# A change to a kernel

A Trainium2 kernel in raw Bass. Each change is traced through the code before it is run; then its result is given, and at the end why.

## The inputs

From the reference program:

~~~python
D_MODEL = 1024
BATCH = 1
SEQ = 512
DEPTH = 1
DEC_BATCH = 8
DEC_SEQ = 1
PAST_LEN = 2048
PAGE_SIZE = 128
MLA_HEADS = 16
Q_LORA = 384
KV_LORA = 256
NOPE_DIM = 64
ROPE_DIM = 32
V_DIM = 64
ROPE_THETA = 10000.0
Q_BLOCK = 128
SM_SCALE = 1.0 / math.sqrt(NOPE_DIM + ROPE_DIM)
SSM_EXPAND = 2
D_INNER = SSM_EXPAND * D_MODEL
SSM_HEAD_DIM = 64
SSM_HEADS = D_INNER // SSM_HEAD_DIM
SSM_GROUPS = 8
HEADS_PER_GROUP = SSM_HEADS // SSM_GROUPS
D_STATE = 128
CONV_W = 4
CONV_DIM = D_INNER + 2 * SSM_GROUPS * D_STATE
SSD_CHUNK = 128
D_FF = 4 * D_MODEL
EPS = 1e-6
IN_SPLITS = (Q_LORA, KV_LORA, ROPE_DIM, D_INNER, CONV_DIM, SSM_HEADS, D_MODEL, D_MODEL)
D_IN_PROJ = sum(IN_SPLITS)
kernel_name = "hybrid_mla_ssd_gated_decode_step"
~~~

The reference program's inputs, by name, type and shape:

~~~text
x_prompt: float32 [1, 512, 1024]
x_sample: float32 [8, 1, 1024]
cache_kv_latent: float32 [1, 160, 128, 256]
cache_k_rope: float32 [1, 160, 128, 32]
state_ssm: float32 [1, 8, 32, 64, 128]
state_conv: float32 [1, 8, 3, 4096]
page_table: int32 [8, 16]
w_in: float32 [1, 1024, 8896]
g_pre_mix: float32 [1, 1024]
g_q: float32 [1, 384]
w_uq: float32 [1, 384, 16, 96]
g_kv: float32 [1, 256]
w_uk: float32 [1, 256, 16, 64]
w_uv: float32 [1, 256, 16, 64]
w_conv: float32 [1, 4, 4096]
b_conv: float32 [1, 4096]
dt_bias: float32 [1, 32]
a_log: float32 [1, 32]
d_skip: float32 [1, 32]
g_ssm: float32 [1, 2048]
w_br_attn: float32 [1, 1024, 1024]
w_br_ssm: float32 [1, 2048, 1024]
w_out: float32 [1, 1024, 1024]
g_post_mix: float32 [1, 1024]
g_pre_mlp: float32 [1, 1024]
w_up: float32 [1, 1024, 4096]
w_down: float32 [1, 4096, 1024]
g_post_mlp: float32 [1, 1024]
~~~

## The kernel

This version passes the check below. Parts that the changes do not touch are left out, as marked.

~~~python
import numpy as np
import concourse.bass as bass
from concourse import mybir
from contextlib import ExitStack
F32 = mybir.dt.float32
F32R = mybir.dt.float32r
I32 = mybir.dt.int32
ALU = mybir.AluOpType
ACT = mybir.ActivationFunctionType
AX = mybir.AxisListType
P = 128
D_MODEL, SEQ, NB = 1024, 512, 8
T = SEQ + NB
HALF = T // 2
PAST, PAGE = 2048, 128
HEADS, Q_LORA, KV_LORA, NOPE, ROPE, V_DIM = 16, 384, 256, 64, 32, 64
# ... lines 17 to 21 left out
SM_SCALE = 1.0 / float(np.sqrt(NOPE + ROPE))
NEG = -1e30
CHUNK = 128
NCH = SEQ // CHUNK
KT = D_MODEL // P
TOKT = 65
N_PHYS = 160
PAGES = PAST // PAGE
RAWW = 3 + SEQ + 4 * NB
# ... lines 31 to 33 left out
HEAD_LIN = ["uq0", "uq1", "uk", "uv", "ql", "bB"]
TAIL_LIN = ["bc"] + [f"s{m}" for m in range(8)]
FIRST_LIN = IN_LIN
STEADY_LIN = HEAD_LIN + ["x0", "sA0", "x1", "bC", "sA1", "b", "sA2", "c", "sA3", "z0", "z1"] + TAIL_LIN
LAST_LIN = HEAD_LIN + ["sA0", "bC", "sA1", "sA2", "sA3"] + TAIL_LIN
FIRST_CH = IN_LIN
STEADY_CH = ["UQ", "UKV"] + IN_LIN + ["SA", "SB"]
# ... lines 41 to 47 stand in the diff
LIN_E = LIN_OV + 1
LIN_F = LIN_E + KT
LIN_N = LIN_F + KT
LIN_G = LIN_N + 2
LIN_H = LIN_G + 8 * 12
CH_C = len(PRE_CH)
CH_D = CH_C + len(FIRST_CH) + 7 * len(STEADY_CH) + len(LAST_CH)
CH_OV = CH_D + 2 * NB
# ... lines 56 to 63 left out
        self.index, self.slot, self.turn = index, slot, turn
    def next(self):
        return Place(self.index + 1, 1 - self.slot, self.turn + self.slot)
def fixed(n):
    return Place(n, n % 2, n // 2)
def looped(base, per, i, k):
    return Place(i * per + (base + k), (base + k) % 2, i * (per // 2) + (base + k) // 2)
# ... lines 71 to 81 left out
class Chain:
    def __init__(self, eng, sem):
        self.eng, self.sem, self.base, self.local, self.i, self.per = eng, sem, 0, 0, 0, 0
    def link(self, ins):
        self.local += 1
        ins.then_inc(self.sem, 1)
        self.eng.wait_ge(self.sem, self.i * self.per + (self.base + self.local))
    def enter(self, i, per):
        self.base += self.local
        self.local, self.i, self.per = 0, i, per
    def leave(self, trips):
        assert self.local == self.per, f"links per iteration: {self.local}, stated {self.per}"
        self.base += trips * self.per
        self.local, self.i, self.per = 0, 0, 0
SMALL = {}
ARENA = 16708
SEMAPHORES = """w_loaded0 w_loaded1 w_split w_used w_hi_done dve_chain act_chain lin_done lin_free
    x_in0 x_in1 x_in2 x_in3 consts_in ones_set pe_gate sp_gate act_gate exp_alog sq_x stat_done rstd_diag norm_val norm_hi act_ready
    dt_raw kpe_ready lat_sq sp_ln cs_ready rows_tr rows_ready kv_val kv_out kpe_out arena_free
    hist_in conv_out raw_act conv_acc conv_tanh xc_ready qbd_hi_s q_ready k_act v_act
# ... lines 102 to 109 stand in the diff
    for name, n in (("gpre", 8), ("gq", 3), ("gkv", 2), ("gssm", 16), ("gpost", 8), ("gpremlp", 8),
                    ("gpostmlp", 8), ("dskip", 16), ("dtbias", 1), ("alog", 1), ("conv", 8 * 4 * 5)):
        SMALL[name] = (at, n)
        at += n
    return at
N_SMALL = _lay_small()
def build_layer(nc, d, o):
    ctx = ExitStack()
    with ctx:
        def sb(name, shape, dt=F32):
            return ctx.enter_context(nc.sbuf_tensor(name, shape, dt))
        def sem(name):
            return ctx.enter_context(nc.semaphore(name))
        w_stage = sb("w_stage", [P, 2, 1024])
        w_hi = sb("w_hi", [P, 2, 1024], F32R)
        w_lo = sb("w_lo", [P, 2, 1024], F32R)
# ... lines 126 to 136 left out
        ident = sb("ident", [P, P])
# ... lines 138 to 140 left out
        ones = sb("ones", [P, P])
        rows = sb("rows", [P, 2, NCH, SSM_HEADS])
        cs3 = sb("cs3", [SSM_HEADS, SEQ + 16])
        csm = sb("csm", [SSM_HEADS, HPG, CHUNK])
        sdm = sb("sdm", [SSM_HEADS, HPG, 16])
        sdec = sb("sdec", [P, 2, 16])
        dtx = sb("dtx", [P, 2, NB])
        ysum = sb("ysum", [P, NB])
        qlat = sb("qlat", [P, 2, NB, HEADS])
# ... lines 150 to 157 stand in the diff
        diag_flat = sb("diag", [P, T])
        diag = diag_flat[:, :].rearrange("p (c t) -> p c t", c=8)
# ... lines 160 to 167 stand in the diff
        def part(n, pat=None, **kw):
            v = arena[:, at[0]:at[0] + n]
            at[0] += n
            assert at[0] <= ARENA, at[0]
            return v.rearrange(pat, **kw) if pat else v
        x_sb = part(KT * T, "p (k t) -> p k t", k=KT)
        sq = part(KT * T, "p (k t) -> p k t", k=KT)
        lat = part(5 * T, "p (k t) -> p k t", k=5)
        dtw = part(5 * T, "p (k t) -> p k t", k=5)
        at[0] = 0
        raw = part(4 * RAWW, "p (k t) -> p k t", k=4)
        Kt = part(2 * T, "p (h t) -> p h t", h=2)
        xc = part(4 * CONVW, "p (k t) -> p k t", k=4)
# ... lines 181 to 190 left out
        rtmp = arena[:, at[0]:at[0] + T]
        Mt = part(512, "p (h l) -> p h l", h=HPG)
        Cx = part(512, "p (h l) -> p h l", h=HPG)
        xdt = part(256)
        xdte = part(256)
        Brow = part(128)
        V = part(512, "p (c v) -> p c v", c=NCH)
        Pq = part(1024, "p (u s) -> p u s", u=2)
        PT = part(512)
        sS = part(2048, "p (t b n) -> p t b n", t=2, b=NB)
        Qt = part(2 * T, "p (h t) -> p h t", h=2)
        at[0] = 0
        kT0 = part(PAGES * 256, "p (j c) -> p j c", j=PAGES)
# ... lines 204 to 214 stand in the diff
        mix = part(KT * T, "p (k t) -> p k t", k=KT)
        sq2 = part(KT * T, "p (k t) -> p k t", k=KT)
        relu = part(2 * T + 68)[:, 68:].rearrange("p (k t) -> p k t", k=2)
        sqsum = part(T, "p (k t) -> p k t", k=1)
        lin = ctx.enter_context(nc.psum_tensor("lin", [P, 2, 2, 512], F32))
        Pb = ctx.enter_context(nc.psum_tensor("Pb", [P, 4, 512], F32))
        def small_of(name, k=0):
            a, _ = SMALL[name]
            return small[:, bass.ds(k + a, 1)] if not isinstance(k, int) else small[:, a + k:a + k + 1]
        def lin_cols(pl, lo=0, hi=P):
            return lin[lo:hi, pl.slot, :, 0:HALF]
# ... lines 226 to 234 left out
        def repeat(ap2, n):
            p_, a_ = ap2.shape
            return ap2.rearrange("p (o a) -> p o a", o=1).to_broadcast([p_, n, a_])
        S = {n: sem(n) for n in SEMAPHORES}
        block = ctx.enter_context(nc.Block())
        @block.sync
        def _(sp):
# ... lines 242 to 245 left out
            def next_chunk(n, slot):
                sp.wait_ge(S["w_split"], n - 1)
# ... lines 248 to 262 left out
            def load_keys(b, odd, latents=range(PAGES), ropes=range(PAGES)):
                lo = 64 + 32 * odd
                for j in sorted(set(latents) | set(ropes)):
                    page = sp.value_load(pages[0:1, bass.ds(b * PAGES + j, 1)], min_val=0, max_val=N_PHYS - 1)
                    if j in latents:
                        sp.dma_start((kT0, kT1)[odd][:, j, :],
                                     d["cache"][bass.ds(page, 1), :, 0:256].rearrange("a p c -> p (a c)")
                                     ).then_inc(S[f"pg_k{odd}"], 16)
                    if j in ropes:
                        sp.dma_start(ropek[lo:lo + 32, j, :],
                                     d["rope"][bass.ds(page, 1), :, :].rearrange("a p c -> p (a c)")
                                     ).then_inc(S[f"pg_k{odd}"], 16)
# ... lines 275 to 286 left out
            sp.wait_ge(S["oa_ready"], KT)
# ... lines 288 to 290 left out
            for i in range(1, NB // 2):
                for odd in range(2):
                    sp.wait_ge(S["sc_done"], i * 2 + (odd - 1))
                    sp.sem_inc(S["sp_gate"], 1)
# ... lines 295 to 298 left out
            sp.wait_ge(S["lin_free"], LIN_OV)
# ... lines 300 to 307 left out
        def _(pool):
            def split(first, last):
                for i in range(0, (last - first) // 2):
                    for j in range(2):
                        slot = (first + j) % 2
                        pool.wait_ge(S["w_hi_done"], i * 2 + (first + j + 1))
                        pool.tensor_tensor(w_lo[:, slot, :], w_stage[:, slot, :], w_hi[:, slot, :].bitcast(F32),
                                           ALU.subtract).then_inc(S["w_split"], 1)
            split(0, CH_G)
            pool.wait_ge(S["n_stat"], 1)
            for k in range(KT):
# ... lines 319 to 321 left out
                else:
                    pool.wait_ge(S["x2_sum"], k)
                    pool.tensor_tensor(sqsum[:, 0, :], sqsum[:, 0, :], sq2[:, k, :], ALU.add).then_inc(S["x2_sum"], 1)
            split(CH_G, N_CHUNKS)
        @block.tensor
        def _(pe):
            def free_slot(pl):
                if not isinstance(pl.index, int) or pl.index >= 2:
                    pe.wait_ge(S["lin_free"], pl.index - 1)
# ... lines 331 to 355 stand in the diff
            def mid_rhs(a, n):
                return [(mid_hi[:, k, :], mid_lo[:, k, :]) for k in range(a, a + n)]
            def statistics(out, src, n):
                for c in range(8):
                    for k in range(n):
                        mm = pe.matmul(out[:, c:c + 1], src[:, k, TOKT * c:TOKT * (c + 1)], ones[:, 0:1],
                                       start=(k == 0), stop=(k == n - 1))
                return mm
            def broadcast_stat(pl):
                free_slot(pl)
                for hf in range(2):
                    mm = pe.matmul(lin[:, pl.slot, hf, 0:HALF], ones[0:TOKT, :], diag[0:TOKT, 4 * hf:4 * hf + 4, :],
                                   start=True, stop=True)
                mm.then_inc(S["lin_done"], 1)
            K8 = [k * P for k in range(KT)]
# ... lines 371 to 373 left out
            statistics(Pb[0:TOKT, 2, 0:8], sq, 2).then_inc(S["stat_done"], 1)
# ... lines 375 to 381 left out
            for c in range(NCH):
                tr = pe.transpose(Pb[:, 3, 128 + 32 * c:160 + 32 * c], dtw[0:32, 0, CHUNK * c:CHUNK * (c + 1)],
                                  ident[0:32, 0:32])
            tr.then_inc(S["rows_tr"], 1)
            pe.wait_ge(S["lat_sq"], 3)
            statistics(Pb[0:TOKT, 2, 8:16], sq[:, 0:3, :], 3).then_inc(S["stat_done"], 1)
            pe.wait_ge(S["lat_sq"], 5)
            statistics(Pb[0:TOKT, 0, 0:8], sq[:, 3:5, :], 2).then_inc(S["stat_done"], 1)
# ... lines 390 to 393 left out
            def group(i):
# ... lines 395 to 412 left out
                def transposes(u):
                    q, pb = u % 4, u % 2
                    pe.wait_ge(S["prob_ready"], g * 8 + (u + 1))
                    for j in range(q + 1):
                        tr = pe.transpose(Pb[:, 2, j * P:(j + 1) * P], Pq[:, pb, j * P:(j + 1) * P], ident[:, :])
                    tr.then_inc(S["pt_done"], 1)
                def values(u):
                    h, q, pb = u // 4, u % 4, u % 2
                    pe.wait_ge(S["pt_ready"], g * 8 + (u + 1))
                    for j in range(q + 1):
                        mm = pe.matmul(Pb[64 * h:64 * h + 64, pb, 0:P], V[:, j, 64 * h:64 * h + 64],
                                       PT[:, j * P:(j + 1) * P], start=(j == 0), stop=(j == q))
                    mm.then_inc(S["pv_done"], 1)
# ... lines 426 to 447 left out
                for h in range(2):
                    linear(c_lin(i, f"uq{h}"), c_chunk(i, "UQ"), [k * 256 + h * P for k in range(3)], mid_rhs(0, 3),
                           opens=(h == 0))
                ch = c_chunk(i, "UKV")
# ... lines 452 to 454 left out
                for c in range(NCH):
                    for k in range(2):
# ... lines 457 to 460 left out
                        for n, (x, w) in enumerate(((a, wh), (a, wl), (b, wh))):
                            mm = pe.matmul(lin[:, pl.slot, 0, c * P:(c + 1) * P], x, w,
                                           start=(k == 0 and n == 0), stop=(k == 1 and n == 2))
                mm.then_inc(S["lin_done"], 1)
                pl = c_lin(i, "ql")
                free_slot(pl)
                pe.wait_ge(S["lin_free"], c_lin(i, "uq1").index + 1)
                for k in range(2):
                    out = lin[:, pl.slot, 0, 16 * k:16 * k + 16]
                    for n, (w, r) in enumerate(((w_hi, qbd_hi), (w_hi, qbd_lo), (w_lo, qbd_hi))):
                        mm = pe.matmul(out, w[:, ch.slot, 256 + k * P:384 + k * P], r[:, :],
                                       start=(n == 0), stop=(n == 2))
                mm.then_inc(S["lin_done"], 1)
# ... lines 474 to 477 left out
                def on_all(name, k):
                    pl = c_lin(i, name)
                    free_slot(pl)
                    for b in range(NB):
                        mm = pe.matmul(lin[:, pl.slot, b // 4, (b % 4) * P:(b % 4 + 1) * P],
                                       xc[:, k, SAMP0 + 4 * b:SAMP0 + 4 * b + 1].to_broadcast([P, P]), ident[:, :],
                                       start=True, stop=True)
                    mm.then_inc(S["lin_done"], 1)
                on_all("bB", 2)
                pe.wait_ge(S["q_ready"], g * 2 + 2)
                pe.wait_ge(S["lin_free"], c_lin(i, "uv").index + 1)
# ... lines 489 to 511 left out
                statistics(Pb[0:TOKT, 2, 0:8], sqg, 2).then_inc(S["g_stat"], 1)
                pe.wait_ge(S["g_diag"], g + 1)
                broadcast_stat(c_lin(i, "bc"))
                for m in range(8):
                    linear(c_lin(i, f"s{m}"), c_chunk(i, "SA" if m < 4 else "SB"),
                           [(m % 4) * P, 512 + (m % 4) * P], mid_rhs(5, 2), opens=(m % 4 == 0),
                           rhs_ready=(S["g_ready"], g * 2) if m == 0 else None)
            group(0)
            for i in range(1, GROUPS):
# ... lines 521 to 578 stand in the diff
            for pr in range(8):
                ch = fixed(CH_OV + pr // 4)
                if pr % 4 == 0:
                    pe.wait_ge(S["w_split"], ch.index + 1)
                for k in range(2):
                    off = (pr % 4) * 256 + k * P
                    view = [x[:, k * P:(k + 1) * P].rearrange("p (b h) -> p b h", b=NB)[:, :, 2 * pr:2 * pr + 2]
                            for x in (olat_hi, olat_lo)]
                    for n, (w, r) in enumerate(((w_hi, view[0]), (w_hi, view[1]), (w_lo, view[0]))):
                        mm = pe.matmul(lin[:, pl.slot, 0, 16 * pr:16 * pr + 16], w[:, ch.slot, off:off + P], r,
                                       start=(k == 0 and n == 0), stop=(k == 1 and n == 2))
                        if pr % 4 == 0 and k == 0 and n == 0:
                            open_chunk(ch, mm)
            mm.then_inc(S["lin_done"], 1)
            pe.wait_ge(S["oa_ready"], KT)
            pe.wait_ge(S["ov_ready"], 2)
# ... lines 595 to 597 left out
            pe.wait_ge(S["mg_ready"], KT)
# ... lines 599 to 602 left out
            statistics(Pb[0:TOKT, 0, 0:8], sqsum, 1).then_inc(S["n_stat"], 1)
# ... lines 604 to 606 left out
            statistics(Pb[0:TOKT, 0, 8:16], sqsum, 1).then_inc(S["n_stat"], 1)
# ... lines 608 to 628 left out
            statistics(Pb[0:TOKT, 0, 0:8], sqsum, 1).then_inc(S["n_stat"], 1)
# ... lines 630 to 632 left out
        def _(act):
            chain = Chain(act, S["act_chain"])
            def done(pl):
                act.wait_ge(S["lin_done"], pl.index + 1)
            def round_chunk(ch):
                act.wait_ge(S[f"w_loaded{ch.slot}"], ch.turn * 16 + 16)
                if not (isinstance(ch.index, int) and ch.index < 2):
                    act.wait_ge(S["w_used"], ch.index - 1)
                act.activation(w_hi[:, ch.slot, :], w_stage[:, ch.slot, :], ACT.Copy).then_inc(S["w_hi_done"], 1)
# ... lines 642 to 646 left out
            act.activation(ahead[:, :], small_of("alog")[0:32, :], ACT.Exp).then_inc(S["exp_alog"], 1)
            round_chunk(fixed(0))
            for k in range(KT):
                act.wait_ge(S["norm_val"], k + 1)
                act.activation(act_hi[:, k, :], sq[:, k, :], ACT.Copy).then_inc(S["norm_hi"], 1)
            round_chunk(fixed(1))
            done(fixed(1))
            act.activation(cols(dtw[0:32, 0, :]), lin_cols(fixed(1), 0, 32), ACT.Identity,
                           bias=small_of("dtbias")[0:32, :]).then_inc(S["dt_raw"], 1)
# ... lines 656 to 674 left out
            def group(i):
# ... lines 676 to 733 left out
                def exponent(u):
                    q, pb = u % 4, u % 2
                    act.wait_ge(S["max_bias"], g * 8 + (u + 1))
                    act.activation(Pq[:, pb, 0:(q + 1) * P], Pb[:, pb, 0:(q + 1) * P], ACT.Exp,
                                   bias=sm[:, 2 + pb:3 + pb], scale=SM_SCALE, accum_out=sm[:, 4 + pb:5 + pb]
# ... lines 739 to 758 left out
                def weights_out(u):
                    q = u % 4
                    act.wait_ge(S["pt_done"], g * 8 + (u + 1))
                    act.activation(PT[:, 0:(q + 1) * P], Pb[:, 2, 0:(q + 1) * P], ACT.Copy).then_inc(S["pt_ready"], 1)
                def output_out(u):
                    h, q, pb = u // 4, u % 4, u % 2
                    act.wait_ge(S["pv_done"], g * 8 + (u + 1))
                    act.activation(at_g(o_attn[64 * h:64 * h + 64], g)[:, q * P:(q + 1) * P],
                                   Pb[64 * h:64 * h + 64, pb, 0:P], ACT.Copy).then_inc(S["o_ready"], 1)
                for c in range(NCH):
# ... lines 769 to 773 left out
                    act.activation(Brow[:, :], lin[:, pl.slot, 1, 256:384], ACT.Copy).then_inc(S["a_row"], 1)
# ... lines 775 to 778 left out
                    act.activation(seg[:, :, :], seg[:, :, :], ACT.Exp).then_inc(S["a_exp"], 1)
# ... lines 780 to 807 left out
                for t in range(2):
                    act.wait_ge(S["g_val"], g * 2 + (t + 1))
                    act.activation(mid_hi[:, 5 + t, :], yT[:, t, :], ACT.Copy).then_inc(S["g_hi"], 1)
# ... lines 811 to 820 left out
            def load_rows(b, first, last):
                for j in range(first, last):
                    page = act.value_load(pages[0:1, bass.ds(b * PAGES + j, 1)], min_val=0, max_val=N_PHYS - 1)
                    act.dma_start(kr[:, j, :], d["cache"][bass.ds(page, 1), :, 256:512].rearrange("a p c -> p (a c)")
                                  ).then_inc(S["pg_r"], 16)
            for k in range(KT):
                act.wait_ge(S["lin_done"], LIN_D)
                act.activation(mid_hi[:, k, 0:SEQ], o_attn[:, k, :], ACT.Copy).then_inc(S["oa_hi"], 1)
            act.wait_ge(S["groups_over"], 3)
            for n in ("st_out0", "st_out1", "state_out", "conv_out"):
                act.wait_ge(S[n], 16 * GROUPS)
            act.wait_ge(S["kpe_out"], 16)
            for j in range(PAGES // 2):
# ... lines 834 to 866 stand in the diff
            round_chunk(fixed(CH_E))
            done(fixed(LIN_OV))
            for h in range(2):
                src = lin[64 * h:64 * h + 64, LIN_OV % 2, 0, 0:128].rearrange("p (k b h) -> p k b h", k=8, h=2)
                act.activation(mid_hi[64 * h:64 * h + 64, :, SEQ:T], src[:, :, :, h], ACT.Copy).then_inc(S["ov_hi"], 1)
            for i in range(0, KT // 2):
                for j in range(2):
                    round_chunk(looped(CH_E, 2, i, j + 1))
                    act.wait_ge(S["mg_val"], i * 2 + (j + 1))
                    act.activation(at_g(act_hi, i * 2 + j), etmp[:, j, :], ACT.Copy).then_inc(S["mg_hi"], 1)
            for i in range(0, KT // 2):
                for j in range(2):
                    pl = looped(LIN_F, 2, i, j)
# ... lines 880 to 885 left out
            for k in range(KT):
                act.wait_ge(S["h_val"], k + 1)
                act.activation(act_hi[:, k, :], mix[:, k, :], ACT.Copy).then_inc(S["h_hi"], 1)
            def up(lin_at, ch_at, blk_slot):
                for j in range(4):
# ... lines 891 to 894 left out
                    act.wait_ge(S["lin_free"], pl.index + 1)
# ... lines 896 to 909 left out
            for k in range(KT):
                if k % 2 == 0 and k < 6:
                    round_chunk(fixed(ca + 9 + k // 2))
                act.wait_ge(S["lin_free"], LIN_H - KT + k + 1)
                act.activation(sq2[:, k, :], acc[:, k, :], ACT.Square).then_inc(S["acc_sq"], 1)
        @block.vector
        def _(dve):
            chain = Chain(dve, S["dve_chain"])
            link = chain.link
            def done(pl):
                dve.wait_ge(S["lin_done"], pl.index + 1)
# ... lines 921 to 931 left out
            def normed(n, src, gain, pl, val, hi_of, lo_of, s_val, s_hi, s_ready, base):
                done(pl)
                def low(k):
                    dve.wait_ge(s_hi, base + k + 1)
                    dve.tensor_tensor(lo_of(k), val(k), hi_of(k).bitcast(F32), ALU.subtract).then_inc(s_ready, 1)
                for k in range(n):
                    dve.scalar_tensor_tensor(cols(val(k)), cols(src(k)), gain(k), lin_cols(pl), ALU.mult, ALU.mult
                                             ).then_inc(s_val, 1)
                    if k:
                        low(k - 1)
                low(n - 1)
                dve.nop().then_inc(S["lin_free"], 1)
# ... lines 944 to 949 stand in the diff
                a, n = SMALL[name]
                link(dve.tensor_scalar(small[:, a:a + n], small[:, a:a + n], 0.5, None, ALU.mult))
            dve.wait_ge(S["exp_alog"], 1)
            link(dve.tensor_scalar(ahead[:, :], ahead[:, :], -1.0, None, ALU.mult))
            for k in range(1, 4):
                dve.wait_ge(S["sq_x"], k + 1)
                add = dve.tensor_tensor(sq[:, 0:2, :], sq[:, 0:2, :], sq[:, 2 * k:2 * k + 2, :], ALU.add)
                if k < 3:
                    link(add)
            add.then_inc(S["x_sum"], 1)
            dve.wait_ge(S["stat_done"], 1)
            inverse_rms(Pb[0:TOKT, 2, 0:8], 1.0 / D_MODEL, S["rstd_diag"])
# ... lines 962 to 964 left out
            def softplus():
# ... lines 966 to 978 left out
                for c in range(NCH):
                    last = dve.tensor_tensor_scan(cs3[:, CHUNK * c:CHUNK * (c + 1)], m_[:, 0:CHUNK],
                                                  u_[:, CHUNK * c:CHUNK * (c + 1)], 0.0, ALU.mult, ALU.add)
                last.then_inc(S["cs_ready"], 1)
# ... lines 983 to 988 left out
            dve.tensor_copy(kpe_s[64:96, :], Kt[64:96, 0, SEQ:T]).then_inc(S["lin_free"], 1)
            for k in range(5):
                done(fixed(2 + k))
                dve.wait_ge(S["lat_sq"], k + 1)
                dve.tensor_copy(cols(lat[:, k, :]), lin_cols(fixed(2 + k))).then_inc(S["lin_free"], 1)
# ... lines 994 to 1013 left out
            def group(i):
# ... lines 1015 to 1017 left out
                def raw_samples(k):
                    if has_in:
# ... lines 1020 to 1024 left out
                        dve.tensor_copy(raw[:, k, SAMP0 + 3:RAWW:4], lin[:, pl.slot, 1, HALF - NB:HALF]
                                        ).then_inc(S["lin_free"], 1)
# ... lines 1027 to 1139 left out
                dve.tensor_copy(cols(Kt[0:64, 1, :]), lin_cols(pl, 64, 128)).then_inc(S["lin_free"], 1)
# ... lines 1141 to 1164 left out
                for t in range(2):
                    link(dve.tensor_tensor(sT[:, :, :], bB, spread(dtx[:, t, :], STATE), ALU.mult))
                    dve.tensor_tensor(sS[:, t], sS[:, t], sT[:, :, :], ALU.add).then_inc(S["st_new"], 1)
                    dve.wait_ge(S["st_new"], g * 2 + (t + 1))
                dve.nop().then_inc(S["lin_free"], 1)
                raw_samples(0)
                row_max(0)
                def sample_y(t):
# ... lines 1173 to 1178 left out
                    if t == 1:
                        dve.nop().then_inc(S["lin_free"], 1)
# ... lines 1181 to 1218 left out
                dve.nop().then_inc(S["lin_free"], 1)
# ... lines 1220 to 1223 left out
                for m in range(8):
                    pl = c_lin(i, f"s{m}")
                    done(pl)
                    dve.tensor_tensor(cols(acc[:, m, :]), cols(acc[:, m, :]), lin_cols(pl), ALU.add
                                      ).then_inc(S["lin_free"], 1)
# ... lines 1229 to 1234 left out
            group(0)
            for i in range(1, GROUPS):
                group(i)
            group(GROUPS)
            dve.drain().then_inc(S["groups_over"], 1)
            for k in range(KT):
                dve.wait_ge(S["oa_hi"], k + 1)
# ... lines 1242 to 1302 stand in the diff
            for h in range(2):
                dve.wait_ge(S["ov_hi"], h + 1)
                src = lin[64 * h:64 * h + 64, LIN_OV % 2, 0, 0:128].rearrange("p (k b h) -> p k b h", k=8, h=2)
                dve.tensor_tensor(mid_lo[64 * h:64 * h + 64, :, SEQ:T], src[:, :, :, h],
                                  mid_hi[64 * h:64 * h + 64, :, SEQ:T].bitcast(F32), ALU.subtract
                                  ).then_inc(S["ov_ready"], 1)
            dve.wait_ge(S["ov_ready"], 2)
            dve.nop().then_inc(S["lin_free"], 1)
            for i in range(0, KT // 2):
                for j in range(2):
                    pl = looped(LIN_E, 2, i, j)
                    m = i * 2 + j
                    done(pl)
                    dve.scalar_tensor_tensor(cols(etmp[:, j, :]), cols(at_g(sga, m)), 1.0, lin_cols(pl),
                                             ALU.add, ALU.mult).then_inc(S["lin_free"], 1)
                    dve.wait_ge(S["lin_free"], pl.index + 1)
                    dve.tensor_tensor(etmp[:, j, :], etmp[:, j, :], at_g(acc, m), ALU.add).then_inc(S["mg_val"], 1)
                    dve.wait_ge(S["mg_hi"], i * 2 + (j + 1))
                    dve.tensor_tensor(at_g(act_lo, m), etmp[:, j, :], at_g(act_hi, m).bitcast(F32), ALU.subtract
                                      ).then_inc(S["mg_ready"], 1)
            dve.memset(acc[:, :, :], 0.0)
            link(dve.memset(sqsum[:, 0, :], 0.0))
            for i in range(0, KT // 2):
                for j in range(2):
                    pl = looped(LIN_F, 2, i, j)
                    dve.wait_ge(S["mix_sq"], i * 2 + (j + 1))
                    dve.tensor_copy(cols(at_g(mix, i * 2 + j)), lin_cols(pl)).then_inc(S["lin_free"], 1)
# ... lines 1330 to 1337 left out
            for k in range(KT):
                link(dve.scalar_tensor_tensor(cols(mix[:, k, :]), cols(mix[:, k, :]), small_of("gpost", k),
                                              lin_cols(pl), ALU.mult, ALU.mult))
                dve.tensor_tensor(x2[:, k, :], x2[:, k, :], mix[:, k, :], ALU.add).then_inc(S["x2_val"], 1)
            dve.nop().then_inc(S["lin_free"], 1)
# ... lines 1343 to 1346 left out
            def up(lin_at, blk_slot, blk):
                for j in range(4):
                    pl = lin_at(j)
                    dve.wait_ge(S["relu_a"], blk * 4 + (j + 1))
                    dve.tensor_tensor(cols(relu[:, j % 2, :]), lin_cols(pl), cols(relu[:, j % 2, :]), ALU.mult
                                      ).then_inc(S["lin_free"], 1)
# ... lines 1353 to 1364 left out
            def down(lin_at, last=False):
                for m in range(8):
                    pl = lin_at(m)
                    done(pl)
                    dve.tensor_tensor(cols(acc[:, m, :]), cols(acc[:, m, :]), lin_cols(pl), ALU.add
                                      ).then_inc(S["lin_free"], 1)
# ... lines 1371 to 1397 left out
def weight_stream(w_in, w_uq, w_uk, w_uv, w_br_attn, w_br_ssm, w_out, w_up, w_down):
# ... lines 1399 to 1402 left out
    def put(*parts):
        at = 0
# ... lines 1405 to 1464 left out
def lay_out(x):
# ... lines 1466 to 1470 left out
    ch = {"x0": 0, "x1": P}
# ... lines 1472 to 1479 left out
    for name, (at, n) in SMALL.items():
# ... lines 1481 to 1484 left out
    at, n = SMALL["conv"]
# ... lines 1486 to 1536 left out
~~~

## The check

Each version is built for the chip and then run in the instruction-level simulator with its race detector on. The run must end, and the outputs must be finite and agree with the reference within bounds. A version can fail by a data race, a semaphore race, a deadlock, NaN or inf, wrong values, a read of memory that it has not written, or a refusal by the build. The simulator fills memory that was never written with NaN and refuses most reads of bytes that still belong to an earlier tile.

## Change 1, to the kernel above

~~~diff
--- before.py
+++ after.py
@@ -41,7 +41,7 @@
 LAST_CH = ["UQ", "UKV", "SA", "SB"]
 PRE_LIN = ["bcx", "misc", "q0", "q1", "q2", "kv0", "kv1", "bcq", "bckv"]
 PRE_CH = ["misc", "q0", "q1", "q2", "kv0", "kv1"]
-ROW_LIN = ["SN", "ga", "PT", "gb", "OL", "OT"]
+ROW_LIN = ["SN", "ga", "gb"]
 LIN_C = len(PRE_LIN)
 LIN_D = LIN_C + len(FIRST_LIN) + 7 * len(STEADY_LIN) + len(LAST_LIN)
 LIN_OV = LIN_D + NB * len(ROW_LIN)
@@ -102,8 +102,8 @@
     sdm_ready sdec_mm st_in0 st_in1 st_new st_out0 st_out1 scores max_bias exp_done prob_ready
     pt_done pt_ready pv_done o_ready csm_ready a_row a_seg a_exp b_ready y_done state_ready state_out
     yg_ready sqg_ready g_stat g_diag g_val g_hi g_ready z_tanh groups_over
-    oa_hi oa_ready pg_k0 pg_k1 pg_r qb_ready sc_done s_bias s_exp  pn_ready ga_tanh gb_tanh
-    olat_hi_s olat_ready ov_hi ov_ready mg_val mg_hi mg_ready
+    oa_hi oa_ready pg_k0 pg_k1 pg_r qb_ready sc_done s_bias s_exp  ga_tanh gb_tanh
+    bias_row top_row m_row m_col s_own s_mix p_tr p_row o_lat o_row o_sum o_done olat_hi_s olat_ready ov_hi ov_ready mg_val mg_hi mg_ready
     x_sum mix_sum x2_sum acc_sum mix_sq x_again n_stat n_diag x2_val x2_sq h_val h_hi h_ready relu_a f_hi f_ready acc_sq y_val y_out""".split()
 def _lay_small():
     at = 0
@@ -150,8 +150,8 @@
         qpe_s = sb("qpe_s", [P, NB, HEADS])
         kpe_s = sb("kpe_s", [P, NB])
         ckv_s = sb("ckv_s", [P, 2, NB])
-        qlb = sb("qlb", [P, 2, HEADS])
-        qpb = sb("qpb", [P, HEADS])
+        qlb = sb("qlb", [P, 2, 32])
+        qpb = sb("qpb", [P, 32])
         olat = sb("olat", [P, 2, NB, HEADS])
         pages = sb("pages", [1, NB * PAGES], I32)
         st = sb("st", [P, 3, 8])
@@ -160,8 +160,6 @@
         snb = sb("snb", [P, 3])
         sm = sb("sm", [P, 8])
         sms = sb("sms", [P, 8])
-        pnd = sb("pnd", [16, 16])
-        pnb = sb("pnb", [P, 16])
         ahead = sb("ahead", [SSM_HEADS, 1])
         arena = sb("arena", [P, ARENA])
         at = [0]
@@ -204,11 +202,18 @@
         kT1 = o_attn[:, :, :].rearrange("p k t -> p (k t)").rearrange("p (j c) -> p j c", j=PAGES)
         kr = part(PAGES * 256, "p (j c) -> p j c", j=PAGES)
         ropek = part(PAGES * PAGE, "p (j t) -> p j t", j=PAGES)
-        Pexp = part(PAST + 4)
-        PTs = part(256, "p (j h) -> p j h", j=PAGES)
+        Pexp = part(PAST // 4)
+        PTs = part(512, "p (i c) -> p i c", i=4)
+        ol_sb = part(256)
+        own_head = part(HEADS)
+        mix_w = part(HEADS)
+        sum_w = part(HEADS)
+        rl = part(HEADS)
+        pnb = part(HEADS)
+        srow = part(256)
+        at[0] = ARENA - KT * T
         sga = part(KT * T, "p (k t) -> p k t", k=KT)
         tg = diag_flat
-        ol_sb = diag_flat[0:16, 0:256]
         at[0] = 0
         x2 = part(KT * T, "p (k t) -> p k t", k=KT)
         etmp = arena[:, at[0]:at[0] + 2 * T].rearrange("p (k t) -> p k t", k=2)
@@ -331,25 +336,34 @@
             def open_chunk(ch, first_matmul):
                 if not isinstance(ch.index, int) or ch.index >= 1:
                     first_matmul.then_inc(S["w_used"], 1)
-            def linear(pl, ch, offs, rhs, opens=True, between=None, rhs_ready=None):
+            def linear(pl, ch, offs, rhs, opens=True, between=None, rhs_ready=None, at_turn=None):
                 if opens:
-                    pe.wait_ge(S["w_split"], ch.index + 1)
+                    pe.wait_ge(S["w_hi_done"], ch.index + 1)
                 free_slot(pl)
                 n = len(offs)
-                first = True
-                for k, (off, (rh, rl)) in enumerate(zip(offs, rhs)):
-                    if between and k == 3 * n // 4:
-                        between()
-                    if rhs_ready:
-                        pe.wait_ge(rhs_ready[0], rhs_ready[1] + (k + 1))
-                    for w, r, p in ((w_hi, rh, 0), (w_hi, rl, 1), (w_lo, rh, 2)):
+                def passes(k, of):
+                    off, (rh, rl) = offs[k], rhs[k]
+                    for w, r, p in of:
+                        r = (rh, rl)[r]
                         for hf in range(2):
                             mm = pe.matmul(lin[:, pl.slot, hf, 0:HALF], w[:, ch.slot, off:off + P],
                                            r[:, hf * HALF:(hf + 1) * HALF],
                                            start=(k == 0 and p == 0), stop=(k == n - 1 and p == 2))
-                            if first and opens:
+                            if opens and k == 0 and p == 0 and hf == 0:
                                 open_chunk(ch, mm)
-                            first = False
+                    return mm
+                for k in range(n):
+                    if at_turn and k in at_turn:
+                        at_turn[k]()
+                    if rhs_ready:
+                        pe.wait_ge(rhs_ready[0], rhs_ready[1] + (k + 1))
+                    passes(k, ((w_hi, 0, 0), (w_hi, 1, 1)))
+                if opens:
+                    pe.wait_ge(S["w_split"], ch.index + 1)
+                if between:
+                    between()
+                for k in range(n):
+                    mm = passes(k, ((w_lo, 0, 2),))
                 mm.then_inc(S["lin_done"], 1)
             def act_rhs(n=KT):
                 return [(act_hi[:, k, :], act_lo[:, k, :]) for k in range(n)]
@@ -521,58 +535,70 @@
                 group(i)
             group(GROUPS)
             pe.drain().then_inc(S["groups_over"], 1)
-            per = len(ROW_LIN)
-            def row(i, odd):
-                b = i * 2 + odd
+            def row_lin(b, name):
+                return fixed(LIN_D + b * len(ROW_LIN) + ROW_LIN.index(name))
+            def row_scores(b):
+                odd, bank = b % 2, b % 2
                 lo = 64 + 32 * odd
-                def pl_of(name):
-                    return looped(LIN_D, 2 * per, i, odd * per + ROW_LIN.index(name))
                 pe.wait_ge(S["qb_ready"], b + 1)
-                pl = pl_of("SN")
+                pl = row_lin(b, "SN")
                 free_slot(pl)
                 for k in range(2):
-                    pe.matmul(lin[0:16, pl.slot, 0, 0:1], qlb[:, k, :], snb[:, k:k + 1], start=(k == 0), stop=False)
-                pe.matmul(lin[0:16, pl.slot, 0, 0:1], qpb[lo:lo + 32, :], snb[lo:lo + 32, 2:3], start=False, stop=True
+                    pe.matmul(lin[0:1, pl.slot, 0, 0:32], snb[:, k:k + 1], qlb[:, k, :], start=(k == 0), stop=False)
+                pe.matmul(lin[0:1, pl.slot, 0, 0:32], snb[lo:lo + 32, 2:3], qpb[lo:lo + 32, :], start=False, stop=True
                           ).then_inc(S["lin_done"], 1)
-                pe.wait_ge(S[f"pg_k{odd}"], i * (32 * PAGES) + 32 * PAGES)
+                pe.wait_ge(S[f"pg_k{odd}"], (b // 2 + 1) * (32 * PAGES))
+                if b >= 2:
+                    pe.wait_ge(S["s_exp"], b - 1)
+                for k in range(2):
+                    for n in range(4):
+                        pe.matmul(Pb[32 * n:32 * n + 32, bank, :], qlb[:, k, :],
+                                  (kT0, kT1)[odd][:, 4 * n:4 * n + 4, k * P:(k + 1) * P], start=(k == 0), stop=False)
                 for n in range(4):
-                    for k in range(2):
-                        pe.matmul(Pb[0:16, n, :], qlb[:, k, :], (kT0, kT1)[odd][:, 4 * n:4 * n + 4, k * P:(k + 1) * P],
-                                  start=(k == 0), stop=False)
-                    mm = pe.matmul(Pb[0:16, n, :], qpb[lo:lo + 32, :], ropek[lo:lo + 32, 4 * n:4 * n + 4, :],
-                                   start=False, stop=True)
+                    mm = pe.matmul(Pb[32 * n:32 * n + 32, bank, :], qpb[lo:lo + 32, :],
+                                   ropek[lo:lo + 32, 4 * n:4 * n + 4, :], start=False, stop=True)
                 mm.then_inc(S["sc_done"], 1)
-                linear(pl_of("ga"), looped(CH_D, 4, i, 2 * odd), K8, act_rhs())
-                pl = pl_of("PT")
-                free_slot(pl)
+            def row_tops(b):
+                pe.wait_ge(S["s_bias"], b + 1)
+                pe.matmul(lin[0:1, row_lin(b, "SN").slot, 1, 0:P], sms[:, 0:1], ident[:, :], start=True, stop=True
+                          ).then_inc(S["top_row"], 1)
+            def row_spread(b):
+                pe.wait_ge(S["m_row"], b + 1)
+                pe.matmul(lin[:, row_lin(b, "SN").slot, 1, P:P + 1], srow[0:1, 0:P], ones[0:1, 0:1], start=True, stop=True
+                          ).then_inc(S["m_col"], 1)
                 pe.wait_ge(S["s_exp"], b + 1)
-                pe.sem_inc(S["pe_gate"], 1)
-                for j in range(PAGES):
-                    tr = pe.transpose(lin[:, pl.slot, 0, 16 * j:16 * j + 16], Pexp[0:16, j * P:(j + 1) * P],
-                                      ident[0:16, 0:16])
-                tr.then_inc(S["lin_done"], 1)
-                linear(pl_of("gb"), looped(CH_D, 4, i, 2 * odd + 1), K8, act_rhs())
-                pl = pl_of("OL")
-                free_slot(pl)
-                pe.wait_ge(S["lin_free"], pl_of("PT").index + 1)
-                pe.wait_ge(S["pg_r"], b * (16 * PAGES) + 16 * PAGES)
-                for j in range(PAGES):
-                    mm = pe.matmul(lin[0:16, pl.slot, 0, 0:256], PTs[:, j, :], kr[:, j, :],
-                                   start=(j == 0), stop=(j == PAGES - 1))
-                mm.then_inc(S["lin_done"], 1)
-                pl = pl_of("OT")
-                free_slot(pl)
-                pe.wait_ge(S["pn_ready"], b + 1)
-                pe.matmul(lin[:, pl.slot, 1, 0:16], ones[0:16, :], pnd[:, :], start=True, stop=True)
-                pe.wait_ge(S["lin_free"], pl_of("OL").index + 1)
-                pe.sem_inc(S["pe_gate"], 1)
+                for i in range(4):
+                    tr = pe.transpose(Pb[:, 2, i * P:(i + 1) * P], Pexp[:, i * P:(i + 1) * P], ident[:, :])
+                tr.then_inc(S["p_tr"], 1)
+            def row_values(b):
+                pe.wait_ge(S["p_row"], b + 1)
+                pe.wait_ge(S["pg_r"], (b + 1) * (16 * PAGES))
+                if b:
+                    pe.wait_ge(S["o_done"], b)
+                for i in range(4):
+                    for n in range(4):
+                        mm = pe.matmul(Pb[32 * n:32 * n + 32, 3, 0:256], PTs[:, i, 32 * n:32 * n + 32],
+                                       kr[:, 4 * n + i, :], start=(i == 0), stop=(i == 3))
+                mm.then_inc(S["o_lat"], 1)
+            def row_merge(b):
+                pe.wait_ge(S["lin_free"], row_lin(b, "SN").index + 1)
+                pe.wait_ge(S["s_own"], b + 1)
+                pe.wait_ge(S["o_row"], b + 1)
+                pe.matmul(Pb[:, 3, 288:304], ones[:, :], sum_w, start=True, stop=False)
+                pe.matmul(Pb[:, 3, 288:304], ones[0:1, :], srow[0:1, 192:208], start=False, stop=True)
+                pe.matmul(Pb[:, 3, 304:320], ones[0:1, :], srow[0:1, 192:208], start=True, stop=True)
                 for k in range(2):
-                    tr = pe.transpose(lin[:, pl.slot, 0, 16 * k:16 * k + 16], ol_sb[:, k * P:(k + 1) * P],
-                                      ident[0:16, 0:16])
-                tr.then_inc(S["lin_done"], 1)
-            for i in range(0, NB // 2):
-                for odd in range(2):
-                    row(i, odd)
+                    mm = pe.matmul(Pb[:, 3, 256 + 16 * k:272 + 16 * k], ol_sb[:, k * P:(k + 1) * P], mix_w,
+                                   start=True, stop=True)
+                mm.then_inc(S["o_sum"], 1)
+            for b in range(NB):
+                row_scores(b)
+                if b:
+                    row_merge(b - 1)
+                linear(row_lin(b, "ga"), fixed(CH_D + 2 * b), K8, act_rhs(),
+                       at_turn={3: lambda: row_tops(b), 7: lambda: row_spread(b)})
+                linear(row_lin(b, "gb"), fixed(CH_D + 2 * b + 1), K8, act_rhs(), between=lambda: row_values(b))
+            row_merge(NB - 1)
             pl = fixed(LIN_OV)
             free_slot(pl)
             pe.wait_ge(S["olat_ready"], 1)
@@ -834,33 +860,36 @@
                 page = act.value_load(pages[0:1, j:j + 1], min_val=0, max_val=N_PHYS - 1)
                 act.dma_start(ropek[64:96, j, :], d["rope"][bass.ds(page, 1), :, :].rearrange("a p c -> p (a c)")
                               ).then_inc(S["pg_k0"], 16)
-            load_rows(0, 0, 12)
-            round_chunk(fixed(CH_D + 1))
-            per = len(ROW_LIN)
+            load_rows(0, 0, PAGES)
             def row(b, last):
                 def pl_of(name):
-                    return looped(LIN_D, per, b, ROW_LIN.index(name))
+                    return fixed(LIN_D + b * len(ROW_LIN) + ROW_LIN.index(name))
                 act.wait_ge(S["s_bias"], b + 1)
-                act.activation(Pexp[0:16, 0:PAST], Pb[0:16, :, :].rearrange("p a b -> p (a b)"), ACT.Exp,
-                               bias=sms[0:16, 2:3], scale=SM_SCALE, accum_out=sms[0:16, 3:4])
-                act.activation(Pexp[0:16, PAST:PAST + 1], Pexp[0:16, PAST:PAST + 1], ACT.Exp,
-                               bias=sms[0:16, 2:3], scale=SM_SCALE).then_inc(S["s_exp"], 1)
+                act.activation(Pexp[:, :], Pb[:, b % 2, :], ACT.Exp, bias=sms[:, 1:2], scale=SM_SCALE,
+                               accum_out=sms[:, 3:4]).then_inc(S["s_exp"], 1)
+                round_chunk(fixed(CH_D + 2 * b + 1))
+                act.wait_ge(S["m_col"], b + 1)
+                act.activation(sms[:, 4:5], lin[:, pl_of("SN").slot, 1, P:P + 1], ACT.Exp, bias=sms[:, 2:3],
+                               scale=-SM_SCALE).then_inc(S["s_mix"], 1)
+                act.wait_ge(S["bias_row"], b + 1)
+                act.activation(srow[0:1, 192:224], srow[0:1, 160:192], ACT.Exp, scale=SM_SCALE).then_inc(S["s_own"], 1)
+                act.wait_ge(S["p_tr"], b + 1)
+                act.activation(PTs[:, :, :], Pb[:, 2, :].rearrange("p (i c) -> p i c", i=4), ACT.Copy
+                               ).then_inc(S["p_row"], 1)
                 done(pl_of("ga"))
                 act.activation(cols(at_g(sga, b)), lin_cols(pl_of("ga")), ACT.Tanh, scale=0.5
                                ).then_inc(S["ga_tanh"], 1)
-                load_rows(b, 12, PAGES)
+                round_chunk(fixed(CH_D + 2 * b + 2))
+                if not last:
+                    act.wait_ge(S["o_lat"], b + 1)
+                    act.sem_inc(S["act_gate"], 1)
+                    load_rows(b + 1, 0, PAGES)
                 done(pl_of("gb"))
                 act.activation(cols(tg[:, :]), lin_cols(pl_of("gb")), ACT.Tanh, scale=0.5).then_inc(S["gb_tanh"], 1)
-                round_chunk(looped(CH_D, 2, b, 2))
-                if not last:
-                    act.wait_ge(S["lin_done"], pl_of("OL").index + 1)
-                    act.sem_inc(S["act_gate"], 1)
-                    load_rows(b + 1, 0, 12)
-                    round_chunk(looped(CH_D, 2, b, 3))
             for b in range(0, NB - 1):
                 row(b, False)
             row(NB - 1, True)
-            act.wait_ge(S["lin_free"], LIN_OV)
+            act.wait_ge(S["o_done"], NB)
             act.activation(olat_hi[:, :], olat[:, :, :, :].rearrange("p k b h -> p (k b h)"), ACT.Copy
                            ).then_inc(S["olat_hi_s"], 1)
             round_chunk(fixed(CH_OV + 1))
@@ -944,6 +973,8 @@
             dve.memset(ones[:, :], 1.0).then_inc(S["ones_set"], 1)
             dve.memset(qbd_hi[:, :].bitcast(F32), 0.0)
             dve.memset(qbd_lo[:, :].bitcast(F32), 0.0)
+            dve.memset(qlb[:, :, :], 0.0)
+            dve.memset(qpb[:, :], 0.0)
             dve.memset(acc[:, :, :], 0.0)
             dve.wait_ge(S["consts_in"], 16 * 6)
             for name in ("conv", "gssm", "gpost"):
@@ -1242,61 +1273,59 @@
                 dve.tensor_tensor(mid_lo[:, k, 0:SEQ], o_attn[:, k, :], mid_hi[:, k, 0:SEQ].bitcast(F32), ALU.subtract
                                   ).then_inc(S["oa_ready"], 1)
             dve.wait_ge(S["groups_over"], 3)
-            per = len(ROW_LIN)
-            def queries(i, odd):
-                lo = 64 + 32 * odd
-                one = bass.ds(i * 2 + odd, 1)
-                dve.tensor_copy(qlb[:, :, :], qlat[:, :, one, :].rearrange("p k o h -> p k (o h)"))
-                dve.tensor_copy(qpb[lo:lo + 32, :], qpe_s[64:96, one, :].rearrange("p o h -> p (o h)"))
-                dve.tensor_copy(snb[:, 0:2], ckv_s[:, :, one].rearrange("p k o -> p (k o)"))
-                dve.tensor_copy(snb[lo:lo + 32, 2:3], kpe_s[64:96, one]).then_inc(S["qb_ready"], 1)
-            def row(i, odd, last=False):
-                b = i * 2 + odd
-                one = bass.ds(b, 1)
+            def queries(b):
+                lo = 64 + 32 * (b % 2)
+                dve.tensor_copy(qlb[:, :, 0:HEADS], qlat[:, :, b, :])
+                dve.tensor_copy(qpb[lo:lo + 32, 0:HEADS], qpe_s[64:96, b, :])
+                dve.tensor_copy(snb[:, 0:2], ckv_s[:, :, b])
+                dve.tensor_copy(snb[lo:lo + 32, 2:3], kpe_s[64:96, b:b + 1]).then_inc(S["qb_ready"], 1)
+            def row_out(b):
+                dve.wait_ge(S["o_sum"], b + 1)
+                link(dve.reciprocal(rl, Pb[:, 3, 288:304]))
+                link(dve.tensor_tensor(pnb, Pb[:, 3, 304:320], rl, ALU.mult))
+                for k in range(2):
+                    link(dve.tensor_tensor(olat[:, k, b, :], Pb[:, 3, 256 + 16 * k:272 + 16 * k], rl, ALU.mult))
+                    ol = dve.scalar_tensor_tensor(olat[:, k, b, :], pnb, ckv_s[:, k, b:b + 1], olat[:, k, b, :],
+                                                  ALU.mult, ALU.add)
+                ol.then_inc(S["o_done"], 1)
+            def row(b):
                 def pl_of(name):
-                    return looped(LIN_D, 2 * per, i, odd * per + ROW_LIN.index(name))
+                    return fixed(LIN_D + b * len(ROW_LIN) + ROW_LIN.index(name))
                 dve.wait_ge(S["sc_done"], b + 1)
-                link(dve.reduce_max(sms[0:16, 0:1], Pb[0:16, :, :].rearrange("p a b -> p (a b)"), AX.X))
-                pl = pl_of("SN")
-                done(pl)
-                link(dve.tensor_tensor(sms[0:16, 1:2], lin[0:16, pl.slot, 0, 0:1], sms[0:16, 0:1], ALU.max))
-                dve.tensor_copy(Pexp[0:16, PAST:PAST + 1], lin[0:16, pl.slot, 0, 0:1]).then_inc(S["lin_free"], 1)
-                dve.tensor_scalar(sms[0:16, 2:3], sms[0:16, 1:2], -SM_SCALE, None, ALU.mult).then_inc(S["s_bias"], 1)
-                dve.wait_ge(S["s_exp"], b + 1)
-                link(dve.tensor_tensor(sms[0:16, 4:5], sms[0:16, 3:4], Pexp[0:16, PAST:PAST + 1], ALU.add))
-                link(dve.reciprocal(sms[0:16, 5:6], sms[0:16, 4:5]))
-                dve.tensor_scalar(pnd[:, :], ident[0:16, 0:16], Pexp[0:16, PAST:PAST + 1], sms[0:16, 5:6],
-                                  ALU.mult, ALU.mult).then_inc(S["pn_ready"], 1)
+                link(dve.reduce_max(sms[:, 0:1], Pb[:, b % 2, :], AX.X))
+                dve.tensor_scalar(sms[:, 2:3], sms[:, 0:1], SM_SCALE, None, ALU.mult)
+                dve.tensor_scalar(sms[:, 1:2], sms[:, 0:1], -SM_SCALE, None, ALU.mult).then_inc(S["s_bias"], 1)
+                if b < NB - 1:
+                    queries(b + 1)
+                if b:
+                    row_out(b - 1)
+                slot = pl_of("SN").slot
+                dve.wait_ge(S["top_row"], b + 1)
+                link(dve.reduce_max(srow[0:1, 128:160], lin[0:1, slot, 1, 0:P].rearrange("p (n h) -> p h n", n=4), AX.X))
+                dve.tensor_tensor(srow[0:1, 0:P].rearrange("p (n h) -> p n h", n=4),
+                                  repeat(lin[0:1, slot, 0, 0:32], 4), repeat(srow[0:1, 128:160], 4), ALU.max
+                                  ).then_inc(S["m_row"], 1)
+                dve.wait_ge(S["m_row"], b + 1)
+                dve.tensor_tensor(srow[0:1, 160:192], lin[0:1, slot, 0, 0:32], srow[0:1, 0:32], ALU.subtract
+                                  ).then_inc(S["bias_row"], 1)
+                dve.wait_ge(S["s_mix"], b + 1)
+                dve.tensor_scalar(mix_w, own_head, sms[:, 4:5], None, ALU.mult)
+                dve.tensor_scalar(sum_w, own_head, sms[:, 4:5], sms[:, 3:4], ALU.mult, ALU.mult
+                                  ).then_inc(S["lin_free"], 1)
+                dve.wait_ge(S["lin_free"], pl_of("SN").index + 1)
                 dve.wait_ge(S["ga_tanh"], b + 1)
                 dve.nop().then_inc(S["lin_free"], 1)
-                if not last:
-                    queries(i + odd, 1 - odd)
-                pl = pl_of("PT")
-                done(pl)
-                dve.tensor_copy(PTs[:, :, :], lin[:, pl.slot, 0, 0:256].rearrange("p (j h) -> p j h", j=PAGES)
-                                ).then_inc(S["lin_free"], 1)
+                dve.wait_ge(S["o_lat"], b + 1)
+                dve.tensor_copy(ol_sb, Pb[:, 3, 0:256]).then_inc(S["o_row"], 1)
                 dve.wait_ge(S["gb_tanh"], b + 1)
                 dve.scalar_tensor_tensor(at_g(acc, b), tg[:, :], 1.0, at_g(acc, b), ALU.add, ALU.mult
                                          ).then_inc(S["lin_free"], 1)
-                pl = pl_of("OL")
-                done(pl)
-                dve.wait_ge(S["lin_free"], pl_of("gb").index + 1)
-                dve.tensor_scalar(ol_sb, lin[0:16, pl.slot, 0, 0:256], sms[0:16, 5:6], None, ALU.mult
-                                  ).then_inc(S["lin_free"], 1)
-                pl = pl_of("OT")
-                done(pl)
-                link(dve.tensor_copy(pnb[:, :], lin[:, pl.slot, 1, 0:16]))
-                for k in range(2):
-                    ol = dve.scalar_tensor_tensor(olat[:, k, one, :].rearrange("p o h -> p (o h)"), pnb[:, :],
-                                                  ckv_s[:, k, one], lin[:, pl.slot, 0, 16 * k:16 * k + 16],
-                                                  ALU.mult, ALU.add)
-                ol.then_inc(S["lin_free"], 1)
-            queries(0, 0)
-            for i in range(0, NB // 2 - 1):
-                for odd in range(2):
-                    row(i, odd)
-            row(NB // 2 - 1, 0)
-            row(NB // 2 - 1, 1, last=True)
+            for n in range(4):
+                link(dve.tensor_copy(own_head[32 * n:32 * n + 32, :], ident[32 * n:32 * n + 32, 32 * n:32 * n + HEADS]))
+            queries(0)
+            for b in range(NB):
+                row(b)
+            row_out(NB - 1)
             dve.wait_ge(S["olat_hi_s"], 1)
             dve.tensor_tensor(olat_lo[:, :], olat[:, :, :, :].rearrange("p k b h -> p (k b h)"),
                               olat_hi[:, :].bitcast(F32), ALU.subtract).then_inc(S["olat_ready"], 1)
~~~

### Trace

1. Hunks in order.
- `ROW_LIN` shrinks to SN, ga, gb: `LIN_OV = LIN_D + 24`.
- Semaphores: `pn_ready` goes; twelve are added (`bias_row` to `o_done`).
- `qlb`, `qpb` widen to 32 columns; `pnd`, `pnb` tensors go.
- Arena: `Pexp` 512, `PTs` 512, `ol_sb` 256, five 16-wide parts, `srow` 256; `sga` moves to the arena's end.
- `linear`: hi passes after `w_hi_done`, lo passes after `w_split`; hooks `at_turn`, `between`.
- PE rows: scores in `Pb` bank b%2 over four quadrants, transposes in bank 2, values and merge in bank 3, small matmuls in the SN slot of `lin`.
- ACT rows: exps, `PTs` copy, moved `round_chunk` and `load_rows`.
- DVE: memsets of `qlb`, `qpb`; new `queries`, `row`, `row_out`, `own_head`.

2. Arena. `kT0` 4096 + `kr` 4096 + `ropek` 2048 = 10240; plus 512 + 512 + 256 + 80 + 256 = 11856. `sga` starts at 16708 − 4160 = 12548. No overlap. `own_head` is written after `dve.wait_ge(S["groups_over"], 3)`.

3. Counts and slots. Per row `lin_done` gets SN, ga, gb; `lin_free` gets the `sum_w` op, the `nop` after `ga_tanh`, the `acc` op: three each. With three places per row, SN(b) and gb(b) share a slot, ga(b) and SN(b+1) the other. `free_slot(gb(b))` waits `lin_free >= index(SN)+1`, raised by `sum_w` after `s_mix`, so after ACT's read of `lin[:, slot, 1, P:P+1]` and after DVE's `bias_row` read. `free_slot(SN(b+1))` needs the `nop` after `ga_tanh`. Both hold.

4. `linear` accumulation. `start` is set only at k == 0, p == 0 for each `hf` bank; the rest accumulate. The hook matmuls and transposes go to the other slot (`row_tops`, `row_spread`) or to `Pb` banks 2 and 3, so no `first_mm` clears an open group's bank. `w_used` for chunk n fires on the first matmul of chunk n, behind all passes of chunk n−1; the Trainium skill (TensorE: Matmul & The Clock Gate) states that matmuls complete in program order. `round_chunk(n+1)` therefore overwrites a finished slot. The row for chunk CH_D+2b+1 needs `w_used >= CH_D+2b`, given by ga(b)'s first matmul, which waits on nothing later in ACT's stream. The `w_hi_done` wait of gb(b) is met, and gb(b+1)'s likewise.

5. Deadlock walk, row 0. PE at k=3 waits `s_bias` 1: DVE gives it after `sc_done` 1. PE at k=7 waits `m_row` 1: DVE gives it after `top_row`. PE waits `s_exp` 1, then gives `p_tr`. ACT runs `m_col`, `bias_row`, `p_tr`, `done(ga)`. In gb, `row_values` waits `p_row` 1 and `pg_r >= 256`, sixteen loads at 16 each. ACT waits `o_lat` before `load_rows(1)` overwrites `kr`. Row 1: `row_merge(0)` precedes ga(1), so `o_sum` 1 is there when DVE reaches `row_out(0)`. Last row: `row_merge(7)`, `row_out(7)`, `o_done` 8 = NB. No cycle among the printed lines; SP's lines 295 to 298 are left out.

6. `sms` across rows. DVE rewrites columns 0 to 2 after `sc_done` b+2. Earlier readers: ACT's column 1 and 2 reads precede `s_mix` b+1, waited on by DVE; PE's `row_tops` read precedes `top_row`. ACT rewrites columns 3 and 4 after `s_bias` b+2, which follows `dve.wait_ge(S["lin_free"], pl_of("SN").index + 1)`. `row_tops` reads column 0, linked before `s_bias`. Closed.

7. `srow`, `Pexp`, `PTs`. `srow[192:224]` is rewritten by ACT after `bias_row` b+2, which follows `top_row` b+2, a matmul issued after `row_merge(b)`. `Pexp` is rewritten after `s_bias` b+2, behind `sc_done` b+2, behind the transposes of row b. `PTs` is rewritten after `p_tr` b+2, behind `row_values(b)`. Bank 2 is rewritten after `p_row` b+1 was waited on in `row_values(b)`. All ordered.

8. PSUM banks. Bank 3: the `ol_sb` copy follows `o_lat`; the merge follows `o_row`; `row_values(b)` waits `o_done >= b`. SN slot bank 1: DVE's `reduce_max` is linked before `m_row`, which PE waits on before writing column P; ACT reads it after `m_col`, while DVE's `bias_row` op reads bank 0. Score banks: DVE's max precedes `s_bias`, ACT's exp follows it, and reuse waits `s_exp >= b-1`. DVE reads SN's `lin[0:1, slot, 0, 0:32]` without `done`, but after `top_row`, a later matmul. In the merge, a second `start=True` in bank 3 clears bits only, after the first group ended. In the scores, each quadrant gets its own `start`, and quadrants are independent.

9. Values. Columns 16 to 31 of `qlb`, `qpb` are zero, so rows 16 to 31 of each quadrant score 0, exp gives 1, and `own_head` is 0 there. Every value is finite. `PTs[:, i, 32n:32n+32]` holds page 4n+i, matching `kr[:, 4 * n + i, :]`. The mix weight is exp(scale·(m_q − m)), with m the maximum over quadrants and the new token. Numerator, denominator and `pnb` agree with the softmax.

10. `queries(b+1)` overwrites `qlb` after `sc_done` b+1, so PE's reads of row b are complete. The memsets lie many linked ops earlier.

11. `row_out`, neighbours on DVE. The sequence is: link(reciprocal), link(`pnb`), link(mult into `olat[:, 0, b]`), stt on `olat[:, 0, b]` unlinked, link(mult into `olat[:, 1, b]`), stt on `olat[:, 1, b]` with `o_done`. Each stt reads what the linked op before it wrote; the slices differ between k. The k=0 stt is followed by a link whose wait DVE passes before `o_done`. Does the next `row_out` rewrite `rl`, `pnb` under a pending read? Linked ops of `row` lie between rows. For the last pair, `row_out(6)` runs inside `row(7)`, whose links and self-waits come before `row_out(7)`. `mix_w`/`sum_w` are rewritten after `o_sum` b+1 was waited on in `row_out`; `ol_sb` likewise. No unordered pair.

12. ACT neighbours. The exp into `Pexp` rewrites `sms[:, 3:4]`; DVE reads it after `s_mix`, a later ACT op on a strict FIFO queue. `tg` is rewritten after `done(gb(b+1))`, whose `free_slot` needs `lin_free` past gb(b)'s `acc` op.

13. Semaphores. ACT issues `round_chunk` for CH_D+1 to CH_D+16 = CH_OV, in order, as before. `lin_free` has one incrementer, DVE, in order.

14. Operands. The Trainium skill (TensorE: Matmul & The Clock Gate) allows tile positions at 0/32/64/96 matching the start partitions: outputs at 32n and rope rows at 64 or 96 comply. The SN group mixes a 128-row and a 32-row tile in one bank as before the change; the merge adds a 1-row tile at row 0 beside a full tile, not two row tiles of one mode. Each DVE op has at most one PSUM input; SBUF inputs start at partition 0. The `lin` slot read through `repeat` steps 0 inside one partition.

15. Weighing. No fault certain on every schedule was found. The riskiest new access is the shared bank 3, closed by `pe.wait_ge(S["o_done"], b)` and `o_row`; next comes the SN slot read, closed by `top_row`. The forecast is a pass, with a race report on a transitively ordered access as the main risk.

Verdict before the run: it passes the check (chance of passing: 66 in 100).

### Result

The version passed the check. It also gave the right result on a Trainium2 chip.

## Why change 1 passed

A near version failed with a data race:

~~~text
PsumBankConflict: PSUM bank conflict (core 0): PE WRITE(Pb) and the earlier DVE READ(Pb) both use PSUM bank 7, partitions 0-31, and nothing orders them: the earlier instruction is DVE instruction #1399 and engine PE is only synchronized with DVE instructions through #1398.
Prior Instruction I-21620 : DVE TensorCopy wait:S[o_lat]>=1 out=[dt.float32@arena_set+11264:[[16708, 128], [1, 256]]] in=[dt.float32@Pb_set+1536:[[2048, 128], [1, 256]]]  update:S[o_row]++1
[cut]
~~~

From that version to this one:

~~~diff
--- before.py
+++ after.py
@@ -584,8 +584,8 @@
                 pe.wait_ge(S["lin_free"], row_lin(b, "SN").index + 1)
                 pe.wait_ge(S["s_own"], b + 1)
+                pe.wait_ge(S["o_row"], b + 1)
                 pe.matmul(Pb[:, 3, 288:304], ones[:, :], sum_w, start=True, stop=False)
                 pe.matmul(Pb[:, 3, 288:304], ones[0:1, :], srow[0:1, 192:208], start=False, stop=True)
                 pe.matmul(Pb[:, 3, 304:320], ones[0:1, :], srow[0:1, 192:208], start=True, stop=True)
-                pe.wait_ge(S["o_row"], b + 1)
                 for k in range(2):
                     mm = pe.matmul(Pb[:, 3, 256 + 16 * k:272 + 16 * k], ol_sb[:, k * P:(k + 1) * P], mix_w,
~~~

Bank 3 of `Pb` is the tight place. `row_values` writes columns 0:256, DVE evacuates them with `dve.tensor_copy(ol_sb, Pb[:, 3, 0:256]).then_inc(S["o_row"], 1)`, and `row_merge` writes columns 256:320 of the same bank.

The deciding rule comes from the Trainium skill (PSUM — Partial Sum Buffer): two engines on one bank and quadrant at once collide even on disjoint columns, so PSUM is guarded by bank, not by address.

The passing version has `pe.wait_ge(S["o_row"], b + 1)` ahead of the first merge matmul. The near version put it after the three matmuls into `Pb[:, 3, 288:304]` and `Pb[:, 3, 304:320]`, guarding only the read of `ol_sb`. Within `row_merge` those three had only the waits on `lin_free` and `s_own` before them, and neither increment waits for the copy.

The message fits: the prior instruction is the DVE TensorCopy that waits `o_lat` >= 1 and updates `o_row`, reading `Pb_set+1536` (3 × 512) and writing `arena_set+11264` (10240 + 512 + 512, `ol_sb`). That read lies in `Pb` bank 3, so the message's bank 7 is `Pb` bank 3. The PE write is cut off; likely it is the first matmul into 288:304 in `row_merge(0)`. That version on a chip: not run.

Reuse by the next row is closed by `pe.wait_ge(S["o_done"], b)`.

The trace in hindsight. The forecast was right. Step 8 decided it: "the merge follows `o_row`" is the order the near version lost, and step 15 named bank 3 as the riskiest access.

Step 11 holds: the k=0 `scalar_tensor_tensor` raises nothing itself, but DVE's queue is in order, so the link on the k=1 multiply behind it covers it. Step 14 is false in "SBUF inputs start at partition 0": `queries` reads `qpe_s[64:96, b, :]` and `kpe_s[64:96, b:b + 1]`, and the `own_head` copies read `ident` from partition `32 * n`. Each of these has one input, so the rule on two SBUF inputs does not touch them.

Step 5 rested partly on SP's left-out lines. The run settles the doubt about transitively ordered accesses, such as the SN read after `top_row`, and the operand questions of step 14.

To carry over. When a change packs several matmul outputs into one PSUM bank that another engine evacuates, check that the wait on the evacuation stands before the first matmul into that bank and quadrant, not just before the one that uses the copied data; disjoint columns do not separate them.
